# Start-up loads and bf16 rounding of the first two slices, narrow-group order, and output piece sizes in a weight-gradient matmul

A Trainium2 kernel in Tile, reviewed for correctness before it was run.

## The reference

~~~python
import numpy as np
def setup_inputs():
    batch, m, k, n = 16, 512, 1024, 768
    return {
        "input": np.random.randn(batch, m, k).astype(np.float32),
        "grad_output": np.random.randn(batch, m, n).astype(np.float32),
    }
def reference(input: np.ndarray, grad_output: np.ndarray) -> np.ndarray:
    grad_weight = np.einsum('bmk,bmn->kn', input, grad_output)
    return grad_weight.astype(np.float32)
import numpy as _np_drawn
_drawn = setup_inputs
def setup_inputs():
    _np_drawn.random.seed(62786533)
    return _drawn()
~~~

## The kernel before

This version passed the check below.

~~~python
from contextlib import ExitStack
import concourse.bass as bass
import concourse.tile as tile
from concourse import bass_utils, mybir
from concourse._compat import with_exitstack
P = 128
NA = 512
SQ = 32
ORDER = (
    "A1! B1 N1 B2! N2 A2 N3! A3 B3 A4! B5 N5 B6! N7 A6 N8! A9! B10 N9 B12! N12! A12! "
    "B15 AB17! n17! AB26! n26! AB41! n41! AB47 A50! B50! N64!"
).split()
WARMUP = [512] * 9 + [128] * 4
XBUFS = 42
@with_exitstack
def kernel_body(
    ctx: ExitStack,
    tc: tile.TileContext,
    input: bass.AP,
    grad_output: bass.AP,
    out: bass.AP,
):
    nc = tc.nc
    bf16 = mybir.dt.bfloat16
    f32 = mybir.dt.float32
    B, M, K = input.shape
    _, _, N = grad_output.shape
    S = B * M // P
    KS = K // P
    NB = N - NA
    NT = NB // P
    KH = K // NA
    X = input.rearrange("b m k -> (b m) k")
    G = grad_output.rearrange("b m n -> (b m) n")
    OUT = out.rearrange("(ks p) n -> p ks n", p=P)
    head = ctx.enter_context(tc.tile_pool(name="head", bufs=1))
    xg = ctx.enter_context(tc.tile_pool(name="xg", bufs=XBUFS))
    accp = ctx.enter_context(tc.tile_pool(name="accp", bufs=1))
    psum = ctx.enter_context(tc.tile_pool(name="psum", bufs=1, space=bass.MemoryType.PSUM))
    acc = accp.tile([P, KS, NA], f32, name="acc")
    acct = accp.tile([P, NT, K], f32, name="acct")
    turned = accp.tile([P, K // SQ, SQ, NT], f32, name="turned")
    xs = [None] * S
    gwide = [None] * S
    gnarrow = [None] * S
    E = mybir.EngineType
    ctx.enter_context(tc.manual_schedule(engines={E.PE, E.DVE, E.Activation}))
    xf = head.tile([P, K], f32, name="xf")
    nc.sync.dma_start(out=xf[0 : P // 2], in_=X[0 : P // 2, :])
    nc.scalar.dma_start(out=xf[P // 2 : P], in_=X[P // 2 : P, :])
    ones = nc.const_aps.tensor(1.0, (P, P), bf16)
    wps = psum.tile([P, NA], f32, name="bank7")
    for i, cols in enumerate(WARMUP):
        nc.tensor.matmul(
            wps[:, 0:cols],
            ones,
            nc.const_aps.tensor(1.0, (P, cols), bf16),
            start=True,
            stop=True,
        )
    for s in range(S):
        gt = xg.tile([P, N], bf16, name="gt")
        nc.gpsimd.dma_start(out=gt, in_=G[s * P : (s + 1) * P, :])
        gwide[s] = gt[:, 0:NA]
        gnarrow[s] = gt[:, NA:N]
        if s > 0:
            xs[s] = xg.tile([P, K], bf16, name="xt")
            nc.gpsimd.dma_start(out=xs[s], in_=X[s * P : (s + 1) * P, :])
    xs[0] = head.tile([P, K], bf16, name="x0")
    for c in range(0, K, 512):
        nc.vector.tensor_copy(out=xs[0][:, c : c + 256], in_=xf[:, c : c + 256])
        nc.scalar.copy(out=xs[0][:, c + 256 : c + 512], in_=xf[:, c + 256 : c + 512])
    def add_out(dst, src):
        nc.vector.tensor_add(out=dst, in0=src, in1=dst)
    def copy_out(dst, src, i):
        if i % 2 == 0:
            nc.vector.tensor_copy(out=dst, in_=src)
        else:
            nc.scalar.copy(out=dst, in_=src)
    def wide_mm(bank, k, s, start, stop, c0=0, c1=NA):
        nc.tensor.matmul(
            bank, xs[s][:, k * P : (k + 1) * P], gwide[s][:, c0:c1], start=start, stop=stop
        )
    def narrow_mm(bank, t, h, s, start, stop):
        nc.tensor.matmul(
            bank,
            gnarrow[s].rearrange("p (r t) -> p t r", t=NT)[:, t],
            xs[s][:, h * NA : (h + 1) * NA],
            start=start,
            stop=stop,
        )
    class Part:
        def __init__(self, matmul, groups, dst):
            self.matmul = matmul
            self.groups = groups
            self.dst = dst
            self.done = 0
            self.first = True
            self.banks = {}
    wide_dst = lambda k: acc[:, k, :]
    narrow_dst = lambda t, h: acct[:, t, h * NA : (h + 1) * NA]
    parts = {
        "A": Part(wide_mm, [(k,) for k in range(KS // 2)], wide_dst),
        "B": Part(wide_mm, [(k,) for k in range(KS // 2, KS)], wide_dst),
        "N": Part(narrow_mm, [(t, h) for h in range(KH) for t in range(NT)], narrow_dst),
    }
    free = [f"bank{i}" for i in range(8)]
    def open_bank(part, i):
        name = free.pop(0)
        part.banks[i] = (name, psum.tile([P, NA], f32, name=name))
    def add_slice(part, i, s, first, last):
        group = part.groups[i]
        name, bank = part.banks[i]
        part.matmul(bank, *group, s, first, last)
        if not last:
            return
        dst = part.dst(*group)
        if part.first:
            copy_out(dst, bank, i)
        else:
            add_out(dst, bank)
        if part is parts["N"] and s == S - 1:
            t, h = group
            hb = NA // SQ
            nc.vector.transpose(
                out=turned[:, h * hb : (h + 1) * hb, :, t],
                in_=dst.rearrange("p (b r) -> p b r", r=SQ),
            )
        free.append(name)
        del part.banks[i]
        if not part.banks:
            part.first = False
    def slice_by_slice(names, upto, close):
        while any(parts[n].done < upto for n in names):
            for n in names:
                part = parts[n]
                s = part.done
                if s == upto:
                    continue
                part.done += 1
                first = not part.banks
                for i in range(len(part.groups)):
                    if first:
                        open_bank(part, i)
                for i in range(len(part.groups)):
                    add_slice(part, i, s, first, close and s == upto - 1)
    def bank_by_bank(part, upto):
        first = part.done
        part.done = upto
        for i in range(len(part.groups)):
            open_bank(part, i)
            for s in range(first, upto):
                add_slice(part, i, s, s == first, s == upto - 1)
    for step in ORDER:
        close = step.endswith("!")
        names = step.rstrip("!").rstrip("0123456789")
        upto = int(step.rstrip("!").lstrip("ABNn"))
        if names.islower():
            bank_by_bank(parts[names.upper()], upto)
        else:
            slice_by_slice(names, upto, close)
    rows_of = out.rearrange("(b r) n -> r b n", r=SQ)
    for a in range(P // SQ):
        c = NA + a * NT * SQ
        nc.scalar.dma_start(
            out=rows_of[:, :, c : c + NT * SQ],
            in_=turned[a * SQ : (a + 1) * SQ].rearrange("p b r t -> p b (r t)"),
        )
    for k in range(KS):
        slices = range(parts["A" if k < KS // 2 else "B"].done, S)
        pieces = [(0, NA)] if k < KS - 1 else [(0, 384), (384, NA)]
        for c0, c1 in pieces:
            name = free.pop(0)
            bank = psum.tile([P, NA], f32, name=name)[:, 0 : c1 - c0]
            for s in slices:
                wide_mm(bank, k, s, s == slices[0], s == slices[-1], c0, c1)
            add_out(acc[:, k, c0:c1], bank)
            free.append(name)
            W = P if k == 0 else NB if k < KS - 1 else c1 - c0
            for c in range(c0, c1, W):
                nc.sync.dma_start(out=OUT[:, k, c : c + W], in_=acc[:, k, c : c + W])
_INS = ['input', 'grad_output']
_OUTS = [((1024, 768), 'float32')]
def kernel(**inputs):
    import numpy as _np
    import concourse.bacc as _bacc
    import concourse.tile as _tile
    from concourse import mybir as _mybir
    from concourse.bass_utils import run_bass_kernel_spmd as _run
    nc = _bacc.Bacc("TRN2", target_bir_lowering=False, num_devices=1)
    arrays, args = {}, []
    for name in _INS:
        a = _np.ascontiguousarray(inputs[name])
        if a.dtype.kind in "iu":
            a = a.astype(_np.int64)
        arrays[f"in_{name}_dram"] = a
        args.append(nc.dram_tensor(f"in_{name}_dram", a.shape, _mybir.dt.from_np(a.dtype), kind="ExternalInput").ap())
    for i, (shape, dtype) in enumerate(_OUTS):
        dt = _mybir.dt.from_np(_np.dtype(dtype))
        args.append(nc.dram_tensor(f"out_{i}_dram", shape, dt, kind="ExternalOutput").ap())
    with _tile.TileContext(nc) as tc:
        kernel_body(tc, *args)
    r = _run(nc, [arrays], core_ids=[0])
    got = tuple(r.results[0][f"out_{i}_dram"] for i in range(len(_OUTS)))
    return got[0]
~~~

## The change

The change aims to start the first real matmuls sooner and to shorten the tail. The wide columns of gradient slice 0, all of input slice 0 and half of input slice 1 now arrive as fp32 over the sync and scalar queues, and VectorE and ScalarE round them to bf16, while the gpsimd casting DMAs bring the rest. The narrow groups take the upper half of K first, one warm-up matmul is dropped, and the last output block is cut into three pieces so that its final add and store are short.

~~~diff
--- before.py
+++ after.py
@@ -9,9 +9,9 @@
 ORDER = (
     "A1! B1 N1 B2! N2 A2 N3! A3 B3 A4! B5 N5 B6! N7 A6 N8! A9! B10 N9 B12! N12! A12! "
     "B15 AB17! n17! AB26! n26! AB41! n41! AB47 A50! B50! N64!"
 ).split()
-WARMUP = [512] * 9 + [128] * 4
+WARMUP = [512] * 9 + [128] * 3
 XBUFS = 42
 @with_exitstack
 def kernel_body(
     ctx: ExitStack,
@@ -44,11 +44,14 @@
     gwide = [None] * S
     gnarrow = [None] * S
     E = mybir.EngineType
     ctx.enter_context(tc.manual_schedule(engines={E.PE, E.DVE, E.Activation}))
-    xf = head.tile([P, K], f32, name="xf")
-    nc.sync.dma_start(out=xf[0 : P // 2], in_=X[0 : P // 2, :])
-    nc.scalar.dma_start(out=xf[P // 2 : P], in_=X[P // 2 : P, :])
+    xf = [head.tile([P, K], f32, name=f"xf{s}") for s in range(2)]
+    gf = head.tile([P, NA], f32, name="gf")
+    nc.sync.dma_start(out=gf, in_=G[0:P, 0:NA])
+    nc.scalar.dma_start(out=xf[0][:, 0:NA], in_=X[0:P, 0:NA])
+    nc.sync.dma_start(out=xf[1][:, NA:K], in_=X[P : 2 * P, NA:K])
+    nc.scalar.dma_start(out=xf[0][:, NA:K], in_=X[0:P, NA:K])
     ones = nc.const_aps.tensor(1.0, (P, P), bf16)
     wps = psum.tile([P, NA], f32, name="bank7")
     for i, cols in enumerate(WARMUP):
         nc.tensor.matmul(
@@ -58,19 +61,29 @@
             start=True,
             stop=True,
         )
     for s in range(S):
-        gt = xg.tile([P, N], bf16, name="gt")
-        nc.gpsimd.dma_start(out=gt, in_=G[s * P : (s + 1) * P, :])
+        pool = head if s == 0 else xg
+        gt = pool.tile([P, N], bf16, name="gt")
+        pool = head if s < 2 else xg
+        xs[s] = pool.tile([P, K], bf16, name=f"x{s}" if s < 2 else "xt")
         gwide[s] = gt[:, 0:NA]
         gnarrow[s] = gt[:, NA:N]
+        g0 = NA if s == 0 else 0
+        nc.gpsimd.dma_start(out=gt[:, g0:N], in_=G[s * P : (s + 1) * P, g0:N])
         if s > 0:
-            xs[s] = xg.tile([P, K], bf16, name="xt")
-            nc.gpsimd.dma_start(out=xs[s], in_=X[s * P : (s + 1) * P, :])
-    xs[0] = head.tile([P, K], bf16, name="x0")
-    for c in range(0, K, 512):
-        nc.vector.tensor_copy(out=xs[0][:, c : c + 256], in_=xf[:, c : c + 256])
-        nc.scalar.copy(out=xs[0][:, c + 256 : c + 512], in_=xf[:, c + 256 : c + 512])
+            x1 = NA if s == 1 else K
+            nc.gpsimd.dma_start(out=xs[s][:, 0:x1], in_=X[s * P : (s + 1) * P, 0:x1])
+    def round_by(engine, dst, src, c0, c1):
+        copy = nc.vector.tensor_copy if engine == "DVE" else nc.scalar.copy
+        copy(out=dst[:, c0:c1], in_=src[:, c0:c1])
+    round_by("DVE", gwide[0], gf, 0, 304)
+    round_by("ACT", gwide[0], gf, 304, NA)
+    for k in range(0, KS // 2, 2):
+        round_by("DVE", xs[0], xf[0], k * P, (k + 1) * P)
+        round_by("ACT", xs[0], xf[0], (k + 1) * P, (k + 2) * P)
+    round_by("DVE", xs[0], xf[0], NA, 6 * P)
+    round_by("ACT", xs[0], xf[0], 6 * P, K)
     def add_out(dst, src):
         nc.vector.tensor_add(out=dst, in0=src, in1=dst)
     def copy_out(dst, src, i):
         if i % 2 == 0:
@@ -101,9 +114,9 @@
     narrow_dst = lambda t, h: acct[:, t, h * NA : (h + 1) * NA]
     parts = {
         "A": Part(wide_mm, [(k,) for k in range(KS // 2)], wide_dst),
         "B": Part(wide_mm, [(k,) for k in range(KS // 2, KS)], wide_dst),
-        "N": Part(narrow_mm, [(t, h) for h in range(KH) for t in range(NT)], narrow_dst),
+        "N": Part(narrow_mm, [(t, h) for h in reversed(range(KH)) for t in range(NT)], narrow_dst),
     }
     free = [f"bank{i}" for i in range(8)]
     def open_bank(part, i):
         name = free.pop(0)
@@ -150,9 +163,12 @@
         for i in range(len(part.groups)):
             open_bank(part, i)
             for s in range(first, upto):
                 add_slice(part, i, s, s == first, s == upto - 1)
-    for step in ORDER:
+    for i, step in enumerate(ORDER):
+        if i == 1:
+            round_by("DVE", xs[1], xf[1], NA, 6 * P)
+            round_by("ACT", xs[1], xf[1], 6 * P, K)
         close = step.endswith("!")
         names = step.rstrip("!").rstrip("0123456789")
         upto = int(step.rstrip("!").lstrip("ABNn"))
         if names.islower():
@@ -167,17 +183,17 @@
             in_=turned[a * SQ : (a + 1) * SQ].rearrange("p b r t -> p b (r t)"),
         )
     for k in range(KS):
         slices = range(parts["A" if k < KS // 2 else "B"].done, S)
-        pieces = [(0, NA)] if k < KS - 1 else [(0, 384), (384, NA)]
+        pieces = [(0, NA)] if k < KS - 1 else [(0, 256), (256, 384), (384, NA)]
         for c0, c1 in pieces:
             name = free.pop(0)
             bank = psum.tile([P, NA], f32, name=name)[:, 0 : c1 - c0]
             for s in slices:
                 wide_mm(bank, k, s, s == slices[0], s == slices[-1], c0, c1)
             add_out(acc[:, k, c0:c1], bank)
             free.append(name)
-            W = P if k == 0 else NB if k < KS - 1 else c1 - c0
+            W = NB if k < 6 else c1 - c0
             for c in range(c0, c1, W):
                 nc.sync.dma_start(out=OUT[:, k, c : c + W], in_=acc[:, k, c : c + W])
 _INS = ['input', 'grad_output']
 _OUTS = [((1024, 768), 'float32')]
~~~

## The check

The check is the build for the chip, then a run in the instruction-level simulator with its race detector on. The run must end, and the outputs must be finite and agree with the reference within bounds. The ways it can end:

A. it passes
B. a data race: two accesses to the same memory (SBUF, PSUM or DRAM) that nothing orders, a PSUM bank conflict among them
C. a semaphore race: a wait that different increments can meet, or an increment or clear that is not ordered with a wait and can change what the wait sees
D. deadlock or hang: instructions wait on each other for ever, whether the build finds the cycle, the simulator stops, or the run times out
E. NaN or inf turns up in an output or on the way
F. wrong values: finite, but they differ from the reference by more than the check allows
G. a read of memory that was never written or still holds another tile's data, or an access out of bounds
H. the build refuses the kernel: no space, an operand or instruction that the hardware rules do not allow, or a check of the builder such as low-precision accumulation
I. the chip stops the program with an error

## The review, before the run

**SBUF space.** This is the place that deserves the least trust, because `head` grows.
- `head`: `xf0` and `xf1` take 4 KiB each, `gf` 2, `gt` 1.5, `x0` and `x1` 2 each. That is 15.5 KiB per partition, against 6 before.
- `xg`: 42 × (1.5 + 2) = 147 KiB.
- `accp`: 16 + 8 + 8 = 32 KiB.

The sum is 194.5 KiB. The Trainium skill, "SBUF — State Buffer", puts the usable space on trn2 at about 208 KiB after the descriptor scratch. That leaves roughly 13 KiB for the constants. A 192 KiB limit would refuse the kernel, but that is the trn1 figure.

**Coverage of the mixed-source tiles.**
- Slice 0 of G: the gpsimd DMA writes `gt[:, 512:768]`, VectorE writes 0:304 and ScalarE 304:512. There is no gap and no overlap.
- `xs[0]`: the k loop writes 0:128 and 256:384 on VectorE, 128:256 and 384:512 on ScalarE. The last two calls write 512:768 and 768:1024. All 1024 columns are written.
- `xs[1]`: the DMA writes 0:512 (`x1 = NA if s == 1`). The two `round_by` calls at `i == 1` write 512:768 and 768:1024.
- `xf[1][:, 0:NA]` is never written, but neither read of `xf[1]` starts below `NA`, so no unwritten byte is read.

**Program order around the late rounding.** It stands after `A1!` and before `B1`. `A1`, `B1` and `N1` read only slice 0. The first reader of `xs[1][:, 512:1024]` is `B2!`, which is traced after both writes, so Tile sees read-after-write and adds the waits.

**Deadlock on the manually ordered engines.** The late rounding on VectorE and ScalarE sits behind the `A1!` evacuations. Those wait only on the `A1` matmuls, which precede `B2!` on PE. The scalar DMAs are issued before any ScalarE copy that waits on them. No cycle forms.

**Slots of `xg`.** `gt` now has 63 tiles (s = 1..63) and `xt` 62 (s = 2..63), each on 42 slots. Slice s still needs slice s − 42 released, exactly as before; only slices that moved to `head` drop out. The last load, s = 63, needs slice 21, whose final reader is in `n26!`, well before `N64!`. Each `head` tag holds one tile and is never reused.

**PSUM banks.** `ORDER` is unchanged, and reversing `h` changes only which group sits at index i. `A1!` takes banks 0–3 and returns them, `B1` takes 4–7, `N1` takes 0–3, and `B2!` frees 4–7 for `A2`. `bank7` of the warm-up is released before `B1` writes it. In the tail all eight banks are free, and the three pieces of k = 7 pop different banks. Each piece has its own start and stop over slices 50–63, so no start clears another open group's bits.

**Narrow result.** Destination, operand slice and transpose all come from the same `(t, h)` tuple, so the reversal stays consistent. Each group still evacuates into its own `acct` region.

**Output.** For k < 6, `W` = 256 gives two stores per block. k = 6 gives one store of 512. k = 7 gives 256, 128 and 128. Columns 0–511 are written once for every k; 512–767 come from `turned`, unchanged. A store of one piece of `acc[:, 7]` may overlap the add of the next, but their columns are disjoint.

**DMA rules.** The new sync and scalar loads are fp32 to fp32; casts remain on gpsimd. This agrees with the Trainium skill, "DMA: Bandwidth & Descriptors", which allows casts only on SWDGE. Tile supplies the completion waits.

**Numerics.** The same fp32 values are rounded to bf16 and summed in fp32 PSUM and SBUF. Only the engine doing the rounding changes.

**Python names.** The outer `i`, `k` and `pool` do not leak into the helpers, which take parameters or use their own loops.

Chances: A 91%, B 2%, C 1%, D 1%, E 0.5%, F 1%, G 1%, H 2%, I 0.5%.

Forecast: A.

## The result

The version passed the check. It also gave the right result on a Trainium2 chip.

## An earlier try

An earlier version of this change deadlocked:

~~~text
DeadlockException: Deadlock detected!
Tile gt_259 (needed by I-261, InstDMACopy from kernel.py::70) is waiting for a slot of tag 'gt' (without tag= or offset=, a tile's tag is its name) of pool 'xg' (bufs=42); all of that tag's slots are held by gt_103, gt_107, gt_111, gt_115, gt_119, gt_123, gt_127, gt_131, gt_135, gt_139, gt_143, gt_147, gt_151, gt_155, gt_159, gt_163, gt_167, gt_171, gt_175, gt_179, gt_183, gt_187, gt_191, gt_195, gt_199, gt_203, gt_207, gt_211, gt_215, gt_219, gt_223, gt_227, gt_231, gt_235, gt_239, gt_243, gt_247, gt_251, gt_255, gt_92, gt_95, gt_99.
Tile xt_264 (needed by I-266, InstDMACopy from kernel.py::73) is waiting for a slot of tag 'xt' (without tag= or offset=, a tile's tag is its name) of pool 'xg' (bufs=42); all of that tag's slots are held by xt_100, xt_104, xt_108, xt_112, xt_116, xt_120, xt_124, xt_128, xt_132, xt_136, xt_140, xt_144, xt_148, xt_152, xt_156, xt_160, xt_164, xt_168, xt_172, xt_176, xt_180, xt_184, xt_188, xt_192, xt_196, xt_200, xt_204, xt_208, xt_212, xt_216, xt_220, xt_224, xt_228, xt_232, xt_236, xt_240, xt_244, xt_248, xt_252, xt_256, xt_260, xt_96.
[cut]
~~~

From that version to this one:

~~~diff
--- before.py
+++ after.py
@@ -62,8 +62,10 @@
             stop=True,
         )
     for s in range(S):
-        gt = xg.tile([P, N], bf16, name="gt")
-        xs[s] = xg.tile([P, K], bf16, name="xt")
+        pool = head if s == 0 else xg
+        gt = pool.tile([P, N], bf16, name="gt")
+        pool = head if s < 2 else xg
+        xs[s] = pool.tile([P, K], bf16, name=f"x{s}" if s < 2 else "xt")
         gwide[s] = gt[:, 0:NA]
         gnarrow[s] = gt[:, NA:N]
         g0 = NA if s == 0 else 0
~~~

## Which parts matter

Each of these was run through the same check:

- the change without its part at lines 13 to 13 (from `WARMUP = [512] * 9 + [128] * 4`) of the kernel before: passed the check

## Why

**Where slice 0 of the input lives.** This is the riskiest place, and the earlier try decides it. That version took every `gt` and every `xt` from `xg`. The changed loop issues no gpsimd load for `xs[0]`, because of `if s > 0:`. The first write to `xs[0]` is therefore a `round_by` call, which stands after the whole load loop.

The tile numbers agree with this.
- One counter serves tiles and instructions. Trip 0 uses 92 (`gt`), 93 (`xt`) and one DMA. Trip 1 starts at `gt_95`, and each later trip uses four numbers.
- So `gt_259` is trip 42, and its load is I-261. `xt_264` is trip 43, and its load is I-266.
- The `gt` holders are `gt_92`, `gt_95` and `gt_99` to `gt_255`, which are trips 0 to 41.
- The `xt` holders are `xt_96` to `xt_260`, which are trips 1 to 42. `xt_93`, the input tile of slice 0, is not among them.

In code order, the loads of the holders and of `gt_259` and `xt_264` all come before the rounding of `xs[0]`, and that comes before the matmuls of `ORDER`.
- Tiles of one tag are first written in code order, so `xt_93` had to wait behind the `xt` tiles of trips 1 to 63.
- Trip 43 waited for one of the 42 held slots to be released. The release needs matmuls that read those slices.
- PE is under `manual_schedule`, and its first real step, `A1!`, reads `xs[0]`. That tile could not be written without a slot, so the circle closed.
- The waiting `gt_259` is held up by the same stopped matmuls.

The present version uses `pool = head if s < 2 else xg` with the name `x0`. That tag has one tile, so the rounding gets its slot whatever `xg` is doing. The version before the change also kept `x0` in `head`.

The diff from the earlier try also moves the `gt` of slice 0 and the input tile of slice 1. Both are first written by a DMA inside the loop, ahead of the later tiles of their tag. By that rule they would have received slots in `xg`. The holders `gt_92` and `xt_96` show that they did. Leaving either one there with `x0` in `head` was not run.

**Slots that are still shared.** With slice 0 and the input tile of slice 1 out of `xg`, a trip s that reuses a slot needs that of slice s − 42. The last trip, 63, needs slice 21. Its last readers are in `AB26!` and `n26!`, ahead of `N64!`, the first step that reads slice 63.

**The late half of `xs[1]`.** The load writes columns 0 to 511, and the `i == 1` block writes 512 to 1023. `ORDER[1]` to `ORDER[3]` are `B1`, `N1` and `B2!`. The first reader of those columns is `B2!`, so the writes are traced first and Tile orders them. With `i == 4`, `B2!` would have been traced before the write and would have read unwritten memory (not run).

**Partial tiles.** `gf` is split at 304, and the gpsimd load of slice 0 begins at `g0 = NA`. Together they cover columns 0 to 767. `xf[1]` is loaded and read only from `NA` to `K`.

**Groups and tail.** The reversed `h` travels with its tuple into the operand, `dst` and the transpose. The three pieces of the last block take separate bank tiles, and they cover 0 to 256, 256 to 384 and 384 to 512 once each.

**Warm-up.** The version with the longer `WARMUP` also passed, so correctness does not rest on that line. No run shown isolates the reversal, the late rounding or the tail split.

## On a chip

The program gave the right result on a Trainium2 chip, so the runs shown give no sign of a fault. The pass says nothing of speed. The Trainium skill, "SBUF — State Buffer", says that VectorE copies in a two-port mode can lock GpSimd out while it writes DMA descriptors, and nothing shown measures whether the new rounding copies delay the casting loads in this way.

## The review in hindsight

The forecast was right. The step that decided it is the pair of statements on slots: "Slice s still needs slice s − 42 released" and "Each `head` tag holds one tile and is never reused."

There is one real gap. The review said of the tiles in `head` that such slices "drop out" of the rotation and that each tag holds one tile. It did not say that `x0`, with its first write where it stands, has to be outside the `xt` tag of `xg`. Its first write follows the load loop, so as an `xt` it would queue behind the `xt` tiles of the whole loop while PE waits for it. The earlier try failed on exactly that.

The review gave its least trust to SBUF space, which it closed with a sum. The deadlock paragraph followed the order of VectorE, ScalarE and PE but did not compare first writes with slot order.

## What to carry to other kernels

When a load is replaced by a load into a staging tile and an on-chip copy, check where the first write of the destination tile now stands in the code. If it has moved behind a loop that fills the tile's own rotating tag, and the first consumer on an engine with fixed order needs that tile, give it a tag of its own or move the write ahead of the loop. Then count the remaining slots: for each trip that reuses a slot, find the last reader of the old tile and confirm that it comes before the first reader of the new one.
